# A change to a kernel

A Trainium2 kernel in Tile. Each change is traced through the code before it is run; then its result is given, and at the end why.

## The inputs

From the reference program:

~~~python
D_MODEL = 1024
BATCH = 1
SEQ = 512
DEPTH = 2
GRID_W = 64
CTX_LEN = 256
FNET_GROUPS = 4
FNET_GROUP_DIM = 128
FNET_WIDTH = FNET_GROUPS * FNET_GROUP_DIM
NA_HEADS = 8
NA_HEAD_DIM = 64
NA_WIDTH = NA_HEADS * NA_HEAD_DIM
NA_KH = 8
NA_KW = 16
NA_SCALE = NA_HEAD_DIM ** -0.5
MLA_HEADS = 8
MLA_Q_LORA = 256
MLA_KV_LORA = 128
MLA_NOPE_DIM = 64
MLA_ROPE_DIM = 32
MLA_V_DIM = 64
MLA_WIDTH = MLA_HEADS * MLA_V_DIM
MLA_SCALE = (MLA_NOPE_DIM + MLA_ROPE_DIM) ** -0.5
ATTN_BLOCK = 128
ROPE_BASE = 10000.0
N_BRANCH = 3
BRANCH_DIM = 512
FFN_HIDDEN = -(-8 * D_MODEL // (3 * 256)) * 256
NORM_EPS = 1e-5
DEEPNORM_ALPHA = (2 * DEPTH) ** 0.25
DEEPNORM_BETA = (8 * DEPTH) ** -0.25
IN_SIZES = (FNET_WIDTH, NA_WIDTH, NA_WIDTH, NA_WIDTH, MLA_Q_LORA, MLA_KV_LORA, MLA_ROPE_DIM, N_BRANCH * D_MODEL)
IN_DIM = int(sum(IN_SIZES))
IN_OFFSETS = [int(v) for v in np.cumsum(IN_SIZES)[:-1]]
DEPTH_2 = 1
HEAD_DIM = 64
BLOCK = 128
SWA_Q_HEADS = 8
SWA_KV_HEADS = 2
WINDOW = 128
def setup_inputs(seed=0):
    out = dict(first_inputs(seed))
    for name, value in second_inputs(seed + 1).items():
        if name != "x":
            out[name + "_2"] = value
    return out
def setup_inputs(seed=0):
    import zlib
    import numpy as np
    out = dict(_drawn_inputs(seed))
    spreads = {}
    factors = {'mla_q_norm_g': 8.0,
     'mla_kv_norm_g': 8.0,
     'w_qr': 3.197,
     'na_rpb': 8.0,
     'lru_ba_2': 27.328,
     'lru_bx_2': 6.132,
     'b_router_group_2': 4.522,
     'b_router_expert_2': 8.0}
    for name, (base, spread) in spreads.items():
        noise = np.random.default_rng([zlib.crc32(name.encode()), seed]).standard_normal(out[name].shape)
        drawn = base * np.exp(spread * noise) if base else spread * noise
        out[name] = jnp.asarray(drawn.astype(out[name].dtype))
    for name, factor in factors.items():
        out[name] = (out[name] * factor).astype(out[name].dtype)
    return out
~~~

## The kernel

This version passes the check below. Parts that the changes do not touch are left out, as marked.

~~~python
from contextlib import contextmanager
import numpy as np
import concourse.bass as bass
import concourse.tile as tile
from concourse import mybir
from concourse._compat import with_exitstack
F32 = mybir.dt.float32
F16 = mybir.dt.float16
BF16 = mybir.dt.bfloat16
I32 = mybir.dt.int32
U32 = mybir.dt.uint32
AF = mybir.ActivationFunctionType
# ... lines 13 to 15 left out
D = 1024
KD = 8
NL = 512
NCX = 256
# ... lines 20 to 26 left out
HI, LO = 0, 1
WS = 64.0
AS = 8.0
# ... lines 30 to 33 left out
CW = 64.0
# ... lines 35 to 48 left out
class Net:
    def __init__(self, ctx, tc, I, out):
        self.ctx, self.tc, self.nc, self.I, self.out = ctx, tc, tc.nc, I, out
# ... lines 52 to 54 left out
        self.xp = ent(tc.tile_pool(name="xp", bufs=1))
        self.sm = ent(tc.tile_pool(name="sm", bufs=2))
        self.wst = ent(tc.tile_pool(name="wst", bufs=4))
        self.w16 = ent(tc.tile_pool(name="w16", bufs=8))
        self.wmod = ent(tc.tile_pool(name="wmod", bufs=2))
# ... lines 60 to 63 left out
    def open_x(self):
        self.xpool = self.tc.tile_pool(name="xres", bufs=1, side="right", reuse_waits="tile")
        xp = self.xpool.__enter__()
# ... lines 67 to 82 left out
        nc, cp, I = self.nc, self.cp, self.I
# ... lines 84 to 100 left out
    def split(self, w, src, n, pool=False):
        nc = self.nc
        nc.scalar.activation(w[:, HI], src, AF.Copy, scale=WS)
        if pool:
            nc.gpsimd.tensor_scalar(src, src, WS, 0.0, op0=ALU.mult, op1=ALU.add)
            nc.gpsimd.tensor_tensor(w[:, LO], src, w[:, HI], op=ALU.subtract)
            return
        nc.vector.scalar_tensor_tensor(w[:, LO], src, WS, w[:, HI], ALU.mult, ALU.subtract)
    def load_w(self, ap, nk, ncol, dest=None):
        n = nk * ncol
        assert n <= 1056
        st = self.wst.tile([128, 1056], F32, tag="wst", name="wst")
        self.nc.sync.dma_start(st[:, :n].rearrange("p (k c) -> p k c", k=nk), ap)
        if dest is None:
            w = self.w16.tile([128, 2, 1056], F16, tag="w16", name="w16")
            self.split(w[:, :, :n], st[:, :n], n)
            return w[:, :, :n].rearrange("p t (k c) -> p t k c", k=nk)
        self.nc.scalar.activation(dest[:, HI], st[:, :n].rearrange("p (k c) -> p k c", k=nk), AF.Copy, scale=WS)
        self.nc.vector.scalar_tensor_tensor(dest[:, LO], st[:, :n].rearrange("p (k c) -> p k c", k=nk), WS,
                                            dest[:, HI], ALU.mult, ALU.subtract)
        return dest
    def mm3(self, outs, lhs, rhs, first=True, last=True):
        mm = self.nc.tensor.matmul
        n = len(lhs)
        for k in range(n):
            s, e = first and k == 0, last and k == n - 1
            for j, o in enumerate(outs):
                mm(o, lhs[k][HI], rhs[j][k][HI], start=s, stop=False)
            for j, o in enumerate(outs):
                mm(o, lhs[k][HI], rhs[j][k][LO], start=False, stop=False)
            for j, o in enumerate(outs):
                self.last_mm = mm(o, lhs[k][LO], rhs[j][k][HI], start=False, stop=e)
    def hilo(self, dst, src, scale):
        nc = self.nc
        nc.scalar.activation(dst[0], src, AF.Copy, scale=scale)
        nc.vector.scalar_tensor_tensor(dst[1], src, scale, dst[0], ALU.mult, ALU.subtract)
# ... lines 137 to 218 left out
        st = fetch(0)
# ... lines 220 to 252 left out
    def mod_cols(self, row, g, cols, bias, mod):
        nc = self.nc
        pt = self.one()
# ... lines 256 to 298 left out
        nc, I = self.nc, self.I
# ... lines 300 to 326 left out
    def ln_pool(self, name):
        with self.tc.tile_pool(name=name, bufs=2, reuse_waits="tile") as self.lp:
# ... lines 329 to 331 left out
        ps = self.one()
# ... lines 333 to 342 left out
        st = self.lp.tile([128, 512], F32, tag="row", name="lnst", bufs=1)
# ... lines 344 to 347 left out
    def ln_chunk(self, x, t0, n, apply, between=None):
# ... lines 349 to 356 left out
        more = ()
        for r, op in ((mu[:, :n], ALU.subtract), (rs, ALU.mult)):
            for k in range(0, KD, 2):
                xs = x[:, k:k + 2, t0:t0 + n]
                nc.vector.tensor_tensor(xs, xs, r[:, None, :].to_broadcast([128, 2, n]), op=op)
            if between and op == ALU.subtract:
                more = (between(x, t0, n, rs),)
        apply(x, t0, n, *more)
    def mod_apply(self, x, t0, n, a, G, B, m, al, save=True, share=False):
# ... lines 366 to 380 left out
        def residual():
            for kt in range(KD):
                xs = x[:, kt, t0:t0 + n]
# ... lines 384 to 393 left out
    def new_a(self):
        self.aL = self.xp.tile([128, 2, KD, NL], F16, tag="aL", name="aL")
        self.aC = self.xp.tile([128, 2, KD, NCX], F16, tag="aC", name="aC")
    def run(self):
        I, v, tc = self.I, self.v, self.tc
# ... lines 399 to 406 left out
        with tc.tile_pool(name="lnin", bufs=2) as lp:
            with tc.tile_pool(name="wmod0", bufs=8) as self.wmod:
# ... lines 409 to 423 left out
        for l in range(DEPTH):
# ... lines 425 to 427 left out
            if not self.last:
# ... lines 429 to 431 left out
                pool = tc.tile_pool(name="ln20", bufs=2, side="right", reuse_waits="tile")
                self.lp = pool.__enter__()
                with tc.tile_pool(name="mvs", bufs=1, side="right", reuse_waits="tile") as self.mv:
# ... lines 435 to 457 left out
    def spans(self, ps, ctx=None, rows=slice(0, 128)):
# ... lines 459 to 462 left out
    def mixer(self, mod):
        nc, tc, I, l, v = self.nc, self.tc, self.I, self.l, self.v
        T = NL if self.last else NT
        self.T = T
        with tc.tile_pool(name=f"mix{l}", bufs=1, reuse_waits="tile") as mp:
# ... lines 468 to 471 left out
            with tc.tile_pool(name=f"fn{l}", bufs=1, reuse_waits="tile") as fp:
                self.fnet(fp, yf)
            with tc.tile_pool(name=f"na{l}", bufs=2, reuse_waits="tile") as ap:
# ... lines 475 to 486 left out
            with tc.tile_pool(name=f"mq{l}", bufs=1, reuse_waits="tile") as qp:
                lat = self.mla_latents(qp)
                with tc.tile_pool(name=f"ml{l}", bufs=2, reuse_waits="tile") as ap:
# ... lines 490 to 504 left out
            with tc.tile_pool(name=f"so{l}", bufs=1, reuse_waits="tile") as op, self.ln_pool(f"ln1{l}"):
# ... lines 506 to 509 left out
                wx = op.tile([128, 4, 2, KD, 128], F16, name="wo")
                wo = [self.load_w(I["w_out"][l, :, 128 * b:128 * b + 128].rearrange("(k p) c -> p k c", p=128), KD, 128,
                                  wx[:, b - 4] if b >= 4 else None) for b in range(KD)]
                self.held = []
                for x, a, t0, n, m, y0 in self.chunks():
                    rhs = [[(self.pair(k)[:, HI, y0:y0 + n], self.pair(k)[:, LO, y0:y0 + n]) for k in range(KD)]]
                    for k0 in (0, 4):
                        ps = self.big()
                        for q in range(4):
                            w = wo[k0 + q]
                            self.mm3([ps[:, 256 * q:256 * q + 256]], [(w[:, HI, k], w[:, LO, k]) for k in range(KD)],
# ... lines 521 to 528 left out
    def branch(self, b, yT, blk, split=False):
        nc, I, l, T = self.nc, self.I, self.l, self.T
        ys = [yT[:, :, :, 0:NL]] + ([] if self.last else [yT[:, :, :, NL:NT]])
        st = {}
        def gate(m):
            kt = 2 * blk + m
            if m == 0:
                st["w"] = self.load_w(I["w_branch"][l, b, :, 256 * blk:256 * blk + 256].rearrange(
                    "(k p) c -> p k c", p=128), 4, 256)
            wg = self.load_w(self.w_cols(2464 + 1024 * b + 128 * kt, 128), KD, 128)
# ... lines 539 to 542 left out
        def proj(m):
# ... lines 544 to 552 left out
            if split:
                s = self.pair(kt)
                self.hilo((s[:, 0], s[:, 1]), self.acc[:, kt + 1], 0.5 * AS * INV)
# ... lines 556 to 559 left out
    def spread(self, fills, work, n0, n1):
        n = n1 - n0
        for i, f in enumerate(work):
            fills.setdefault(n0 + i * n // len(work), []).append(f)
# ... lines 564 to 576 left out
    def fnet(self, fp, yT):
        nc, I, T = self.nc, self.I, self.T
        ctx = not self.last
        W = T + (2 if ctx else 1)
# ... lines 581 to 589 left out
        for g in range(4):
            w = self.load_w(self.w_cols(128 * g, 128), KD, 128)
# ... lines 592 to 594 left out
            nc.scalar.activation(f, ps[:, :T], AF.Copy, scale=1.0 / WS)
            z = fp.tile([128, W], F32, tag="fz32", name="fz32", bufs=2)
# ... lines 597 to 607 left out
            h = fp.tile([128, 2, W], F16, tag="fz", name="fz", bufs=4)
            self.hilo((h[:, 0], h[:, 1]), z, 1.0)
            fz.append(h)
        if self.late:
            self.late[0]()
        for g in range(4):
            h = fz[g]
            ps = self.big()
            for i in range(T // 128):
                odd = (i // 2 if i < 4 else i) % 2
                c, k = slice(128 * i, 128 * i + 128), slice(128 * odd, 128 * odd + 128)
                self.mm3([ps[:, c]], [(h[:, HI, c], h[:, LO, c])], [[(cd[:, HI, k], cd[:, LO, k])]])
            self.mm3([ps[:, T:W]], [(cd[:, HI, 0:128], cd[:, LO, 0:128])], [[(h[:, HI, T:W], h[:, LO, T:W])]])
            pt = fp.tile([128, 2, T], F16, tag="fp", name="fp", bufs=2)
            self.hilo((pt[:, 0], pt[:, 1]), ps[:, :T], 1.0 / CS)
# ... lines 623 to 628 left out
            for j, (t0, m, mat) in enumerate(((0, 2, cn), (512, 1, cc)) if ctx else ((0, 2, cn),)):
                nk = 128 * m + 1
                py = self.one()
                for o, c in ((0, slice(0, nk)), (128 * m, slice(nk, 256 * m))):
                    q = [slice(t0 + o + 128 * i, t0 + o + 128 * i + 128) for i in range(m)]
                    self.mm3([py[:, c]], [(pt[:, HI, k], pt[:, LO, k]) for k in q],
# ... lines 635 to 643 left out
                if m == 2:
                    parts = ((0, 252, slice(8, 260), slice(511, 259, -1)), (252, 3, slice(1, 4), slice(7, 4, -1)))
                    nc.vector.tensor_copy(y[:, 0:5:4], cp[:, 255:257])
                else:
                    parts = ((0, 127, slice(513, 640), slice(767, 640, -1)),)
# ... lines 649 to 652 left out
            self.hilo((yT[:, 0, g], yT[:, 1, g]), y, 1.0)
# ... lines 654 to 656 left out
    def turn_rows(self, pool, P, nh, ntile):
        nc = self.nc
        n = nh * ntile * 128
        p16 = pool.tile([128, 2, n], F16, tag="p16", name="p16", bufs=2)
# ... lines 661 to 663 left out
        hi, lo = (p16[:, t].rearrange(pat, **kw) for t in (HI, LO))
        nc.scalar.activation(hi, P, AF.Copy)
        nc.vector.tensor_tensor(lo, P, hi, op=ALU.subtract)
        for t in (HI, LO):
            nc.sync.dma_start_transpose(out=ph[:, t].rearrange("p (b q) -> p b q", q=128), in_=p16[:, t])
        return ph
    def times_v(self, ph, nh, ntile, vs, O):
        for h in range(nh):
            lhs, rhs = [], []
            for j in range(ntile):
                o = 128 * (ntile * h + j)
                lhs.append((ph[:, HI, o:o + 128], ph[:, LO, o:o + 128]))
                rhs.append(vs(h, j))
            self.mm3([O(h)], lhs, [rhs])
# ... lines 678 to 685 left out
    def finish_pair(self, O, y, dst):
        self.nc.tensor.transpose(O[:, 256:384], y.rearrange("p h d -> p (h d)"), self.ident)
        self.hilo(dst, O[:, 256:384], 1.0)
    def project_v(self, vt, w, tiles, ncol):
        ps = self.big()
        i0, ni = tiles[0], len(tiles)
        for i in tiles:
            a, c = (self.aL, 128 * i) if i < 4 else (self.aC, 128 * (i - 4))
            lhs = [(a[:, HI, k, c:c + 128], a[:, LO, k, c:c + 128]) for k in range(KD)]
            rhs = [(w[:, HI, k], w[:, LO, k]) for k in range(KD)]
            self.mm3([ps[:, 256 * (i - i0):256 * (i - i0) + ncol]], lhs, [rhs])
        src = ps.rearrange("p (i c) -> p i c", c=256)[:, :ni, :ncol]
        self.hilo((vt[:, 0, i0:i0 + ni], vt[:, 1, i0:i0 + ni]), src, 1.0 / WS)
    def na_prep(self, ap, pr, out):
        nc, I, l, T = self.nc, self.I, self.l, self.T
        SC = 0.125 / (AS * AS)
        c0 = 128 * pr
        st = {}
        def make_q():
            wq = self.load_w(self.w_cols(512 + c0, 128), KD, 128)
# ... lines 706 to 708 left out
            self.hilo((q[:, 0], q[:, 1]), ps[:, :T], 1.0 / WS)
        def make_k():
            wk = self.load_w(self.w_cols(1024 + c0, 128), KD, 128)
# ... lines 712 to 714 left out
            self.hilo((k[:, 0], k[:, 1]), ps[:, :NT], 1.0 / WS)
        def make_v(part):
            if part == 0:
                st["wv"] = self.load_w(self.w_cols(1536 + c0, 128), KD, 128)
# ... lines 719 to 731 left out
    def na(self, ap, yT, pr, pre):
        SC = 0.125 / (AS * AS)
        out = [self.na_unit(ap, pre, pr, i, (yT[:, 0, pr, 128 * i:128 * i + 128], yT[:, 1, pr, 128 * i:128 * i + 128]),
                            SC) for i in range(4)]
        if not self.last:
            for i in range(2):
                t = NL + 128 * i
                out.append(self.ctx_unit(ap, pre, pr, i, (yT[:, 0, pr, t:t + 128], yT[:, 1, pr, t:t + 128]), SC))
        return out
    def na_unit(self, ap, pre, pr, i, dst, SC):
# ... lines 742 to 746 left out
        tq = slice(128 * i, 128 * i + 128)
        for h in range(2):
            r = slice(64 * h, 64 * h + 64)
            lhs = [(q[r, HI, tq], q[r, LO, tq])]
            for o, c in ((0, m0), (256, NL)):
                self.mm3([Sv[:, h, o:o + 256]], lhs, [[(k[r, HI, c:c + 256], k[r, LO, c:c + 256])]])
# ... lines 753 to 767 left out
        def vs(h, j):
            c = slice(64 * h, 64 * h + 64)
# ... lines 770 to 787 left out
    def ctx_unit(self, ap, pre, pr, i, dst, SC):
# ... lines 789 to 795 left out
        tq = slice(NL + 128 * i, NL + 128 * i + 128)
        for h in range(2):
            qh, kh = qk[h]
            self.mm3([Sv[:, h]], [(qh[:, HI, tq], qh[:, LO, tq])], [[(kh[:, HI, NL:NT], kh[:, LO, NL:NT])]])
# ... lines 800 to 805 left out
        def vs(h, j):
            c = slice(64 * h, 64 * h + 64)
# ... lines 808 to 813 left out
    def mla_latents(self, qp):
        nc, tc, I, l, T = self.nc, self.tc, self.I, self.l, self.T
# ... lines 816 to 821 left out
        pool = tc.tile_pool(name=f"mlp{l}", bufs=1, reuse_waits="tile")
        pp = pool.__enter__()
        def normed(ps_list, nt, dst, g):
            pm = self.big()
            raw = []
            for j, ps in enumerate(ps_list):
# ... lines 828 to 835 left out
                raw.append(c)
# ... lines 837 to 839 left out
            for j, c in enumerate(raw):
                nc.vector.scalar_tensor_tensor(c[:, :nt], c[:, :nt], g[:, j:j + 1], rs, ALU.mult, ALU.mult)
                self.hilo((dst[:, 0, j], dst[:, 1, j]), c[:, :nt], 1.0)
        ps_q = []
        for m in range(2):
            w = self.load_w(self.w_cols(2048 + 128 * m, 128), KD, 128)
            ps = self.big()
            self.dense(w, self.acts(), range(KD), None, 0, outs=self.spans(ps))
            ps_q.append(ps)
        normed(ps_q, T, cqn, gq)
        w = self.load_w(self.w_cols(2304, 128), KD, 128)
        ps = self.big()
        self.dense(w, self.acts(True), range(KD), None, 0, outs=self.spans(ps, True))
        normed([ps], NT, ckn, gkv)
        w = self.load_w(I["w_kr"][l].rearrange("(k p) c -> p k c", p=128), KD, 64)
        ps = self.big()
        lhs = [(w[:, HI, k], w[:, LO, k]) for k in range(KD)]
        rhs = [[(a[:, HI, k], a[:, LO, k]) for k in range(KD)] for a in self.acts(True)]
        self.mm3(self.spans(ps, True, slice(0, 64)), lhs, rhs)
# ... lines 859 to 861 left out
        self.hilo((krn[:, 0], krn[:, 1]), kr, 1.0)
        pool.__exit__(None, None, None)
        return cqn, ckn, krn
    def mla_prep(self, ap, pr, out, cqn, ckn, krn):
        nc, I, l, T = self.nc, self.I, self.l, self.T
        st = {}
        def make_kv():
            wkv = self.load_w(I["w_ukv"][l, pr][:, None], 1, 256)
            pk = self.big()
            self.mm3(self.spans(pk, True), [(wkv[:, HI, 0, 0:128], wkv[:, LO, 0, 0:128])],
                     [[(ckn[:, HI, 0, 0:NL], ckn[:, LO, 0, 0:NL])], [(ckn[:, HI, 0, NL:], ckn[:, LO, 0, NL:])]])
            st["k"] = []
            for h in range(2):
                kh = ap.tile([96, 2, NT], F16, tag="kh", name="kh", bufs=4)
                self.hilo((kh[0:64, 0], kh[0:64, 1]), pk[64 * h:64 * h + 64, :NT], 1.0 / WS)
                nc.gpsimd.dma_start(kh[64:96], krn)
                st["k"].append(kh)
            vt = st["v"] = ap.tile([128, 2, 6, 128], F16, tag="vm", name="vm")
            pv = self.big()
            for i in range(6):
                t = slice(128 * i, 128 * i + 128)
                self.mm3([pv[:, t]], [(ckn[:, HI, 0, t], ckn[:, LO, 0, t])],
                         [[(wkv[:, HI, 0, 128:256], wkv[:, LO, 0, 128:256])]])
            self.hilo((vt[:, 0], vt[:, 1]), pv[:, :NT].rearrange("p (i c) -> p i c", c=128), AS / WS)
        def make_q(h):
            if h == 0:
                st["w"] = self.load_w(I["w_q"][l, :, 256 * pr:256 * pr + 256].rearrange("(k p) c -> p k c", p=128), 2,
# ... lines 889 to 895 left out
            nc.scalar.activation(q32[0:64], pq[0:64, :NL], AF.Copy, scale=1.0 / WS)
            self.rope(q32[64:96], pq[64:96, :NL], pq[96:128, :NL], 64, 1.0 / WS)
            self.hilo((qh[:, 0, :NL], qh[:, 1, :NL]), q32, 1.0)
            if not self.last:
                self.hilo((qh[:, 0, NL:], qh[:, 1, NL:]), pq[0:96, NL:NT], 1.0 / WS)
            st["q"].append(qh)
# ... lines 902 to 904 left out
    def mla(self, ap, yT, pr, pre):
# ... lines 906 to 911 left out
        if not self.last:
            for i in range(2):
                t = NL + 128 * i
                out.append(self.ctx_unit(ap, pre, pr, i, (yT[:, 0, pr, t:t + 128], yT[:, 1, pr, t:t + 128]), SC))
        return out
    def rope(self, dst, x, xs, p0, scale):
        nc = self.nc
        nc.vector.tensor_tensor(xs, xs, self.ctab[p0 + 32:p0 + 64], op=ALU.mult)
        nc.vector.scalar_tensor_tensor(dst, x, scale, self.ctab[p0:p0 + 32], ALU.mult, ALU.mult)
        nc.vector.scalar_tensor_tensor(dst, xs, scale, dst, ALU.mult, ALU.add)
    def mla_head(self, ap, pre, pr, i, h, sh, dst, SC):
# ... lines 923 to 926 left out
        tq = slice(128 * i, 128 * i + 128)
        qh, kh = qk[h]
        S = self.big()
        self.mm3([S[:, 0:NL], S[:, NL:NT]], [(qh[:, HI, tq], qh[:, LO, tq])],
# ... lines 931 to 939 left out
        c = slice(64 * h, 64 * h + 64)
# ... lines 941 to 945 left out
    def ffn(self, S2, mod):
        nc, tc, I, l, T, v = self.nc, self.tc, self.I, self.l, self.T, self.v
        parts = (8, 8, 6)
        K1, KL = sum(parts[:-1]), parts[-1]
        with tc.tile_pool(name=f"ff{l}", bufs=1, reuse_waits="tile") as fp:
            hs = []
            wr = fp.tile([128, 2, KL, D], F16, name="wr")
            segs = [slice(0, NL)] + ([] if self.last else [slice(NL, NT)])
            for blk in range(KF):
                c = slice(128 * blk, 128 * blk + 128)
                wg = self.load_w(I["w_ffn_gate"][l, :, c].rearrange("(k p) c -> p k c", p=128), KD, 128)
                pg = self.big()
                wu = self.load_w(I["w_ffn_up"][l, :, c].rearrange("(k p) c -> p k c", p=128), KD, 128)
# ... lines 959 to 971 left out
                nc.vector.scalar_tensor_tensor(t, t, 0.5 * AS * INV * INV, pu[:, :T], ALU.mult, ALU.mult)
                h = fp.tile([128, 2, T], F16, tag="h", name="h", bufs=10)
                nc.scalar.copy(h[:, 0], t)
                nc.vector.tensor_tensor(h[:, 1], t, h[:, 0], op=ALU.subtract)
                hs.append(h)
# ... lines 977 to 979 left out
                if blk + 1 in (parts[0], K1):
                    k0 = 0 if blk + 1 == parts[0] else parts[0]
                    kn = blk + 1 - k0
                    for kt in range(KD):
                        w = self.load_w(I["w_ffn_down"][l, 128 * k0:128 * (k0 + kn), 128 * kt:128 * kt + 128].rearrange(
# ... lines 985 to 988 left out
                        self.mm3(self.spans(ps), lhs, rhs)
# ... lines 990 to 998 left out
            for b in range(KL):
                k = K1 + b
                self.load_w(I["w_ffn_down"][l, 128 * k:128 * k + 128, None, :], 1, D, wr[:, :, b:b + 1])
            for x, a, t0, n, m, y0 in self.chunks():
                for hh in range(2):
                    ps = self.big()
                    for q in range(4):
                        kt = 4 * hh + q
                        c = slice(128 * kt, 128 * kt + 128)
                        lhs = [(wr[:, HI, k, c], wr[:, LO, k, c]) for k in range(KF - K1)]
                        rhs = [(hs[K1 + k][:, HI, y0:y0 + n], hs[K1 + k][:, LO, y0:y0 + n]) for k in range(KF - K1)]
                        self.mm3([ps[:, 256 * q:256 * q + 256]], lhs, [rhs])
# ... lines 1011 to 1039 left out
        ps = self.one()
# ... lines 1041 to 1043 left out
    def natural(self, x, t0, n, v):
# ... lines 1045 to 1056 left out
        for kt in range(KD):
# ... lines 1058 to 1061 left out
            nc.scalar.copy(hi, cols(t))
            nc.vector.tensor_tensor(lo, cols(t), hi, op=ALU.subtract)
    def mod2(self):
        nc, I = self.nc, self.I
        cp = self.bp2 = self.ctx.enter_context(self.tc.tile_pool(name="b2", bufs=1, reuse_waits="tile"))
        self.rows = {g: cp.tile([128, 512], F32, name=f"mrow{g}") for g in (1, 2)}
        self.rd = self.tc.dram_tile([4, D], F32, name="mod_rows")
        self.modB = cp.tile([128, 48, 1], F32, name="mod2")
        self.bg = self.modvec_sums(I["w_mod_2"], (2,), self.v("b_mod2"), self.modB,
                                   lambda: [self.xp.tile([128, 2, 1024], F32, tag="aC", name="mv2")[:, 0]],
                                   keep=self.rows)
    def mod2_end(self):
        nc, tc, I, cp = self.nc, self.tc, self.I, self.bp2
        self.Am = self.affine("Am", self.v("norm_mix"), None, self.modB, 0, 1, 1)
        self.hd = tc.dram_tile([NL, D], F32, name="h_rows")
        self.yd = tc.dram_tile([2 * NL, D], F32, name="y_rows")
# ... lines 1078 to 1081 left out
    def router_consts(self):
        nc, I, cp = self.nc, self.I, self.bp2
        st = cp.tile([128, KD, 20], F32, name="rst")
# ... lines 1085 to 1087 left out
        ps = self.one()
# ... lines 1089 to 1094 left out
        nc.vector.tensor_tensor(st, st, G.to_broadcast([128, KD, 20]), op=ALU.mult)
        self.wr = cp.tile([128, 2, KD, 20], F16, name="wr")
        self.split(self.wr, st, KD * 20)
# ... lines 1098 to 1105 left out
    def mod_rows(self):
        nc, I = self.nc, self.I
        b = self.sm.tile([128, 512], F32, tag="mrow", name="bmrow", bufs=1)
        for g in (1, 2):
# ... lines 1110 to 1113 left out
            if g == 1:
                nc.vector.tensor_scalar(h, h, INV, None, op0=ALU.mult)
                nc.vector.tensor_scalar(r[64:128], r[64:128], AS, None, op0=ALU.mult)
            else:
                nc.gpsimd.dma_start(b, I["bmod_rows"][2])
                nc.vector.tensor_scalar(h, h, 1.0, AS, op0=ALU.add, op1=ALU.mult)
# ... lines 1120 to 1123 left out
    def bcast_rows(self, lp, tp):
        nc, I = self.nc, self.I
        bc = []
        for i in range(4):
            t = self.wmod.tile([128, D], F32, tag="wmod", name="brow") if i < 2 else \
                (tp, lp)[i - 2].tile([128, D], F32, name=f"brow{i}", bufs=1)
            nc.sync.dma_start(t, self.rd[i].partition_broadcast(128))
            bc.append(t)
        self.nfin = lp.tile([128, D], F32, name="nfin")
# ... lines 1133 to 1154 left out
        return u
    def second(self):
        nc, tc, I, cp = self.nc, self.tc, self.I, self.cp
        with tc.tile_pool(name="sb", bufs=1, reuse_waits="tile") as bp:
            with tc.tile_pool(name="lru", bufs=1, side="right", reuse_waits="tile") as rp:
                yT = self.hybrid(bp, rp, self.a2)
        with tc.tile_pool(name="fin", bufs=1, reuse_waits="tile") as lp:
            self.moe(lp, yT)
    def out_proj(self, lp, op, yT):
# ... lines 1164 to 1170 stand in the diff
            ps = self.big()
            for js in parts:
                self.mm3([ps[:, j:j + 512] for j in js], [(yT[:, HI, k, c], yT[:, LO, k, c]) for k in range(KD)],
                         [[(w[:, HI, j:j + 512], w[:, LO, j:j + 512]) for w in wo] for j in js])
            return ps
        ss = op.tile([128, 4, 2], F32, name="oss")
        ms = op.tile([128, 4], F32, name="oms")
        self.rl = lp.tile([128, 4], F32, name="orl")
        ps0 = project(0, ((0, 512),))
        for i in range(4):
# ... lines 1181 to 1183 left out
            (nc.vector.tensor_copy if i % 2 else nc.scalar.copy)(xn[:, i], ps)
        ps = ps0
        for i in range(4):
            c = slice(128 * i, 128 * i + 128)
            nxt = project(i + 1, ((0, 512),) if i < 2 else ((0,), (512,))) if i < 3 else None
            t = op.tile([128, D], F32, tag="ot", name="ot")
            pt = self.big()
            for h in range(2):
                f = slice(512 * h, 512 * h + 512)
                ks = slice(4 * h, 4 * h + 4)
                nc.vector.tensor_tensor(t[:, f], ps[:, f], self.gm[:, f], op=ALU.mult)
                nc.vector.tensor_tensor(xn[:, i, f], xn[:, i, f], t[:, f], op=ALU.add)
                for k in range(4 * h, 4 * h + 4):
                    nc.tensor.transpose(pt[:, 128 * k:128 * k + 128], xn[:, i, 128 * k:128 * k + 128], self.ident)
                self.hilo((aT[:, 0, ks, c], aT[:, 1, ks, c]), pt[:, f].rearrange("p (k t) -> p k t", k=4), AS)
# ... lines 1199 to 1202 left out
            r = slice(0 if i == 1 else i, i + 1)
            n = r.stop - r.start
            nc.vector.tensor_tensor(ms[:, r], ss[:, r, 0], ss[:, r, 1], op=ALU.add)
            nc.vector.tensor_scalar(ms[:, r], ms[:, r], 1.0 / D, EPS2, op0=ALU.mult, op1=ALU.add)
            rs = self.rsqrt(ms[:, r], [128, n], op, f"osr{i}")
            nc.vector.tensor_scalar(self.rl[:, r], rs, INV, None, op0=ALU.mult)
            for m in range(n):
                j = r.start + m
                h = op.tile([128, D], F32, tag="oh", name="oh")
# ... lines 1212 to 1233 left out
    def hybrid(self, bp, rp, a):
        nc, tc, I = self.nc, self.tc, self.I
        w2 = I["w_in_2"]
        def wload(c0, n):
            return self.load_w(w2[:, c0:c0 + n].rearrange("(k p) c -> p k c", p=128), KD, n)
        def pair(c0, n=2, early=False):
            ps = self.big()
            ws = [wload(c0 + 128 * m, 128) for m in range(n)]
            for c in (slice(0, 32), slice(32, 64)) if early else (slice(0, 64),):
                for m, w in enumerate(ws):
                    t = lambda x: x.rearrange("p (r c) -> p r c", r=8)[:, :, c] if early else x
                    self.mm3([t(ps[:, 512 * m:512 * m + 512])], [(w[:, HI, k], w[:, LO, k]) for k in range(KD)],
                             [[(t(a[:, HI, k]), t(a[:, LO, k])) for k in range(KD)]])
            return ps
        def tokens(c0, widths):
            ps = self.big()
            o = 0
            for n in widths:
                w = wload(c0 + o, n)
                for i in range(4):
                    c = slice(128 * i, 128 * i + 128)
                    self.mm3([ps[:, 256 * i + o:256 * i + o + n]], [(a[:, HI, k, c], a[:, LO, k, c]) for k in range(KD)],
# ... lines 1256 to 1258 left out
        qA = self.xp.tile([128, 2, 4, 512], F16, tag="aC", name="qA")
# ... lines 1260 to 1270 left out
        nc.vector.tensor_scalar(og, self.v("out_gain"), AS, None, op0=ALU.mult)
        def queries(b, **k):
            ps = pair(256 * b, **k)
            self.hilo((qA[:, 0, 2 * b:2 * b + 2], qA[:, 1, 2 * b:2 * b + 2]), ps.rearrange("p (m t) -> p m t", m=2),
                      1.0 / WS)
        nc.vector.memset(xb, 0.0)
        ps = pair(640, early=True)
        nc.scalar.activation(xb[:, :, 3:515], ps.rearrange("p (m t) -> p m t", m=2), AF.Copy, scale=INV)
        ps = pair(896, early=True)
# ... lines 1280 to 1286 left out
        self.hilo((vA[:, 0], vA[:, 1]), tok[:, :, 0:128], 1.0 / WS)
# ... lines 1288 to 1295 left out
        ps = pair(512, 1)
        self.hilo((kA[:, 0], kA[:, 1]), ps[:, :512], 1.0 / WS)
        def two(c0, t):
            ps = pair(c0)
            self.hilo((t[:, 0], t[:, 1]), ps.rearrange("p (m t) -> p m t", m=2), 1.0 / WS)
        def values():
            tok = tokens(1664, (128, 128))
            self.hilo((vC[:, 0], vC[:, 1]), tok, 1.0 / WS)
        with tc.tile_pool(name="att", bufs=2, reuse_waits="tile") as ap:
            self.nph = HH
            units = self.swa(ap, qA, kA, vA, yA, ss)
            prep, more = self.fox(ap, qC, kC, vC, lf, yC, ss)
# ... lines 1308 to 1310 left out
            for u in range(3, 14):
                fills.setdefault(u, []).append(step)
            for u in range(13, 13 + 6):
                fills.setdefault(u, []).append(lambda: next(heads(), None))
            heads = lambda: out.get("heads") or out.setdefault("heads", self.normed_heads(bp, yA, ss[:, 0:4], out["yT"], 0, og))
            self.pipeline(units + more, fills, DH)
# ... lines 1317 to 1323 left out
    def rg_lru(self, rp, xb, gb, out, og):
        nc, I, v = self.nc, self.I, self.v
        cw, cb = v("conv_w"), v("conv_b")
        half = lambda: self.wmod.tile([128, 1024], F32, tag="wmod", name="half").rearrange("p (m t) -> p m t", m=2)
        xc = half()
# ... lines 1329 to 1335 left out
        self.hilo((xh[:, 0], xh[:, 1]), xc, AS)
        wl = self.load_w(I["w_lru"], 4, 128)
# ... lines 1338 to 1342 left out
        for g in range(2):
            ps = self.big()
            t = rp.tile([128, 2, 512], F32, name=f"gate{g}")
            for m in range(2):
                o = ps[:, 512 * m:512 * m + 512]
                i = 2 * g + m
                self.mm3([o], [(wl[:, HI, i], wl[:, LO, i])], [[(xh[:, HI, m], xh[:, LO, m])]])
                nc.scalar.activation(t[:, m], o, AF.Tanh, scale=0.5 * INV, bias=hb[:, i:i + 1])
            gates.append(t)
# ... lines 1352 to 1360 left out
        t2 = half()
# ... lines 1362 to 1399 left out
    def swa(self, ap, qA, kA, vA, yA, ss):
        nc, I = self.nc, self.I
        SC = 0.125 / (AS * AS)
# ... lines 1403 to 1408 left out
        def unit(n, j0):
            w = 256 if n else 128
            k0 = 128 * (n - 1) if n else 0
            q = slice(128 * n, 128 * n + 128)
# ... lines 1413 to 1415 left out
            for j in range(2):
                for h in range(2):
                    r = slice(64 * h, 64 * h + 64)
                    self.mm3([Sv[:, h, j, :w]], [(qA[r, HI, j0 + j, q], qA[r, LO, j0 + j, q])],
# ... lines 1420 to 1440 left out
            nc.vector.tensor_scalar(sums, sums, AS, None, op0=ALU.mult)
# ... lines 1442 to 1453 left out
    def fox(self, ap, qC, kC, vC, lf, yC, ss):
        nc, I = self.nc, self.I
        SC = 0.125 / (AS * AS)
# ... lines 1457 to 1463 left out
        st = {}
        def prep():
# ... lines 1466 to 1473 left out
            t = self.xp.tile([128, 7, 512], F32, tag="aL", name="ck")
# ... lines 1475 to 1487 left out
        def unit(n, ps):
            w = 128 * n + 128
            nh = 2 * len(ps)
            q = slice(128 * n, 128 * n + 128)
            S = self.big()
            Sv = S.rearrange("p (h c) -> p h c", h=2)
            for i, p in enumerate(ps):
                c = slice(w * i, w * i + w)
                for h in range(2):
                    r = slice(64 * h, 64 * h + 64)
                    self.mm3([Sv[:, h, c]], [(qC[r, HI, p, q], qC[r, LO, p, q])],
                             [[(kC[r, HI, p, :w], kC[r, LO, p, :w])]], last=False)
                    nc.tensor.matmul(Sv[:, h, w * i + w - 128:w * i + w], ib, mb, start=False, stop=True)
            for i, p in enumerate(ps):
                c = slice(w * i, w * i + w)
# ... lines 1503 to 1518 left out
            nc.vector.tensor_scalar(sums[:, :nh], sums[:, :nh], AS, None, op0=ALU.mult)
# ... lines 1520 to 1532 left out
    def router(self, mp, a):
        nc, I = self.nc, self.I
# ... lines 1535 to 1539 left out
        ps = self.one()
        pv = ps[:, :128].rearrange("p (i c) -> p i c", c=32)[:, :, :20]
        for i in range(4):
            c = slice(128 * i, 128 * i + 128)
            self.mm3([pv[:, i]], [(a[:, HI, k, c], a[:, LO, k, c]) for k in range(KD)],
# ... lines 1545 to 1577 left out
    def router_weights(self, mp, pad, top, o1, w, spread):
# ... lines 1579 to 1593 left out
        nc.vector.scalar_tensor_tensor(sm[:, 2], sm[:, 2], CW, sm[:, 0], ALU.mult, ALU.mult)
# ... lines 1595 to 1597 left out
        nc, I = self.nc, self.I
# ... lines 1599 to 1601 left out
        ps = self.one()
# ... lines 1603 to 1646 left out
    def slots(self, ep, items):
# ... lines 1648 to 1653 left out
                for i in range(4):
                    nc.tensor.matmul(ps[:, 2 * k:2 * k + 2], M[:, i], vals[:, i, c0:c0 + 2], start=i == 0, stop=i == 3)
            return ps[:, 0:2 * n].rearrange("p (k c) -> p k c", c=2)
        for place, _ in items:
            M = ep.tile([128, 4, 128], F16, tag="eM", name="eM", bufs=4)
            nc.vector.tensor_tensor(M, self.iotah[:, None, :].to_broadcast([128, 4, 128]),
                                    place[:, :, None].to_broadcast([128, 4, 128]), op=ALU.is_equal)
            Ms.append(M)
        ix = ep.tile([128, 4, 2], U32, tag="eix", name="eix", bufs=6)
        nc.vector.tensor_scalar(ix[:, :n], gather(0), OOB, None, op0=ALU.add)
# ... lines 1664 to 1670 stand in the diff
        ind = ep.tile([128, 4, 4, 16], F32, tag="eind", name="eind", bufs=1)
        nc.vector.tensor_scalar(ind[:, 0], self.xt, float(m), None, op0=ALU.is_equal)
        nc.vector.tensor_tensor(ind[:, 1], ind[:, 0], self.pl, op=ALU.mult)
        r = ep.tile([128, 4, 4], F32, tag="er", name="er", bufs=2)
        nc.vector.tensor_reduce(r[:, 0], ind[:, 1], AX.X, ALU.add)
        v = ep.tile([128, 4, 4], F32, tag="exv", name="exv", bufs=2)
        for c in range(4):
            nc.vector.tensor_tensor(ind[:, 1 + c % 3], ind[:, 0], self.vals[:, :, :, c], op=ALU.mult)
            nc.vector.tensor_reduce(v[:, :, c], ind[:, 1 + c % 3], AX.X, ALU.add)
        vals = ep.tile([128, 4, 4], F16, tag="exh", name="exh", bufs=2)
        nc.vector.tensor_copy(vals, v)
        place = ep.tile([128, 4], F16, tag="exp", name="exp", bufs=2)
        nc.vector.tensor_copy(place, r[:, 0])
        q = ep.tile([128, 3, 16], F32, tag="eq", name="eq", bufs=1)
# ... lines 1685 to 1687 left out
        e = ep.tile([128, 1], F32, tag="ee", name="ee", bufs=1)
        nc.vector.tensor_reduce(e, q[:, 2], AX.X, ALU.add)
        ei = ep.tile([128, 1], I32, tag="ei", name="ei", bufs=2)
        nc.vector.tensor_copy(ei, e)
        return place, vals, ei
    def load_expert(self, e, b, st):
        nc, I = self.nc, self.I
        if b == 4 or b == 5:
            nc.sync.dma_start(st, self.of_expert(I["w_down"], e, 128 * (b - 4), 128))
            return st
        v = st.rearrange("p (k g c) -> p k g c", k=2, g=2)
# ... lines 1699 to 1716 stand in the diff
        return w[bass.ds(e, 1), r0:r0 + n, :].rearrange("a k c -> (a k) c")
    def expert_no(self, ei):
        return self.nc.values_load(ei[0:1, 0:1], engines=(mybir.EngineType.SP,), min_val=0, max_val=15)
    def fetch(self, n, ix):
        hg = self.hg[n % 4]
        self.nc.gpsimd.indirect_dma_start(
            out=hg, out_offset=None, in_=self.hd, in_offset=bass.IndirectOffsetOnAxis(ap=ix[:, 0:1], axis=0),
            bounds_check=NL - 1, oob_is_err=False)
        return hg
    def turn(self, ep, hg):
        nc = self.nc
        hT = ep.tile([128, 2, KD, 128], F16, tag="ehT", name="ehT", bufs=2)
        pt = self.big()
        for k in range(KD):
            nc.tensor.transpose(pt[:, 128 * k:128 * k + 128], hg[:, 128 * k:128 * k + 128], self.ident)
        self.hilo((hT[:, 0], hT[:, 1]), pt.rearrange("p (k t) -> p k t", k=KD), 1.0)
        return hT
    def expert_up(self, ep, hT, W):
        nc = self.nc
        pg = self.one()
        self.mm3([pg], [(hT[:, HI, k], hT[:, LO, k]) for k in range(KD)],
                 [[(W[k // 2][:, HI, k % 2], W[k // 2][:, LO, k % 2]) for k in range(KD)]])
        t = ep.tile([128, 256], F32, tag="et", name="et", bufs=2)
        nc.scalar.activation(t, pg[:, 0:256], AF.Tanh, scale=0.5 * INV)
        nc.vector.scalar_tensor_tensor(t, t, 1.0, pg[:, 0:256], ALU.add, ALU.mult)
        nc.vector.scalar_tensor_tensor(t, t, 0.5 * AS * INV * INV, pg[:, 256:512], ALU.mult, ALU.mult)
        return t
    def expert_down(self, ep, t, W, ix, ws):
        nc = self.nc
# ... lines 1746 to 1757 stand in the diff
            out=self.yd, out_offset=bass.IndirectOffsetOnAxis(ap=ix[:, 1:2], axis=0), in_=y, in_offset=None,
            bounds_check=2 * NL - 1, oob_is_err=False)
        for o in self.scat:
            self.tc.declare_no_dep(st.ins, o.ins, reason="rows of other pairs")
        self.scat.append(st)
# ... lines 1763 to 1775 stand in the diff
            with tc.tile_pool(name="moe", bufs=1, reuse_waits="tile") as ep:
                self.experts(ep, xn, W0)
    def experts(self, ep, xn, W0):
        nc, tc = self.nc, self.tc
        hg = self.bp2.tile([128, 4, D], F32, tag="x2", name="hg")
        nc.gpsimd.memset(hg, 0.0)
        self.hg = [hg[:, i] for i in range(4)]
        self.ey = self.xp.tile([128, 2, D], F32, tag="aC", name="ey")
        self.scat = []
        steps = self.dispatch(ep)
        next(steps)
        N = 16 + NX
        ix, ws, W, T = {}, {}, {}, {}
        hT = {}
        rows = {}
        def prepare_slots(ns):
            items = []
            for n in ns:
                if n < 16:
                    items.append((self.V[:, :, n], self.vals[:, :, n]))
                else:
                    place, vals, rows[n] = self.extra(ep, n - 16)
                    items.append((place, vals))
            g = self.slots(ep, items)
            ix.update(zip(ns, next(g)))
            return lambda: ws.update(zip(ns, next(g)))
        more = [self.bp2.tile([128, 4, D], F32, tag="a", name="wsa"), self.xp.tile([128, 4, D], F32, tag="aL", name="wsb")]
        self.more = [t[:, k] for t in more for k in range(4)]
        hgs = {}
        more = []
        for ns in ((0,), (1, 2, 3)):
            more.append(prepare_slots(ns))
# ... lines 1808 to 1814 stand in the diff
        next(steps)
        for n in range(N):
            if (n + 2) % 4 == 0 and n + 2 < N:
                prepare_slots(range(n + 2, min(n + 6, N)))()
            if n + 2 < N:
                hgs[n + 2] = self.fetch(n + 2, ix[n + 2])
            if 0 < n < N - 1:
                hT[n + 1] = self.turn(ep, hgs[n + 1])
                W[n + 1] = self.expert_weights(n + 1, n + 1 if n + 1 < 16 else self.expert_no(rows[n + 1]))
            T[n] = self.expert_up(ep, hT[n], W[n])
            if n:
                self.expert_down(ep, T[n - 1], W[n - 1], ix[n - 1], ws[n - 1])
        self.expert_down(ep, T[N - 1], W[N - 1], ix[N - 1], ws[N - 1])
        extra = nc.values_load(self.nx[0:1, 0:1], min_val=0, max_val=7)
        with tc.If(extra > NX):
            for m in range(NX, 7):
                place, vals, row = self.extra(ep, m)
                (ixm,), (wsm,) = self.slots(ep, [(place, vals)])
                h = self.turn(ep, self.fetch(m, ixm))
                Wm = self.expert_weights(N + m, self.expert_no(row))
                self.expert_down(ep, self.expert_up(ep, h, Wm), Wm, ixm, wsm)
        self.fy = self.bp2.tile([128, 2, 2, D], F32, tag="a", name="fy")
        ss = ep.tile([128, 4], F32, name="fss")
# ... lines 1838 to 1844 left out
        for i in range(0, 4, 2):
            s = ss[:, i:i + 2]
            nc.vector.tensor_scalar(s, s, 1.0 / D, EPS2, op0=ALU.mult, op1=ALU.add)
            rs = self.rsqrt(s, [128, 2], ep, "fr")
# ... lines 1849 to 1860 left out
def _constants():
# ... lines 1862 to 1883 left out
    ab = np.where((dist >= 0) & (dist < 128), -slopes[:, None, None] * dist * (8.0 * AS * AS), NEG)
# ... lines 1885 to 1907 left out
def prepare(i):
# ... lines 1909 to 1946 left out
    qa = w[:, :512].reshape(D, 2, 4, 64).transpose(0, 2, 1, 3).reshape(D, 512)
    o["w_in_2"] = np.concatenate([qa, w[:, 512:640], w[:, 768:1024], w[:, 1024:1280], w[:, 1280:1536], w[:, 1536:1792],
                                  w[:, 1792:2048], w[:, 640:768], w[:, 2048:2052]], 1)
    o["w_mod_2"], o["w_out_2"] = f["w_mod_2"][0], f["w_out_2"][0]
# ... lines 1951 to 1960 left out
    for g, n in enumerate(("lru_wa_2", "lru_wx_2")):
        for b in range(8):
            r = slice(32 * (b % 4), 32 * (b % 4) + 32)
# ... lines 1964 to 1966 left out
def kernel(**inputs):
# ... lines 1968 to 1971 left out
    I = {k: nc.dram_tensor(f"in_{k}", a.shape, mybir.dt.from_np(a.dtype), kind="ExternalInput").ap()
         for k, a in arrays.items()}
    out = nc.dram_tensor("out_0", (NL, D), F32, kind="ExternalOutput").ap()
# ... lines 1975 to 1977 left out
    return r.results[0]["out_0"].reshape(1, NL, D)
~~~

## The check

Each version is built for the chip and then run in the instruction-level simulator with its race detector on. The run must end, and the outputs must be finite and agree with the reference within bounds. A version can fail by a data race, a semaphore race, a deadlock, NaN or inf, wrong values, a read of memory that it has not written, or a refusal by the build. The simulator fills memory that was never written with NaN and refuses most reads of bytes that still belong to an earlier tile. Tile gives a tile its slot at its first write; tiles of one tag take their slots in the order in which the code first writes them, while other ready work may be reordered; a deadlock over slots is found when the kernel is built. The race detector takes semaphore waits and drains, with what follows from them, as order. Queue order serves between TensorE's matmuls and transposes, except in the row-tile case below; on another engine it does not order a compute instruction's write after an earlier compute instruction's read, whatever the distance. It also counts as data races, when nothing orders them, two engines on one PSUM bank and 32-partition quadrant, reads included; two matmuls from different row tiles of one tiling mode into one bank and quadrant; and two Pool instructions in which different Q7 cores both read or both write the same 16 partitions, the cores being counted from each operand's start partition. A wait on an engine's compute instruction covers its earlier compute instructions. Most reads of SBUF or PSUM bytes last written under another tensor's name are refused, padding included.

## Change 1, to the kernel above

~~~diff
--- before.py
+++ after.py
@@ -1164,7 +1164,10 @@
         nc = self.nc
         xn = self.xn = lp.tile([128, 4, D], F32, name="xn")
         self.bcast_rows(lp, op)
-        wo = [self.load_w(self.I["w_out_2"][128 * k:128 * k + 128, None, :], 1, D)[:, :, 0] for k in range(KD)]
+        spare = lambda: self.wdn.tile([128, 1024], F32, tag="wdn", name="wdn").bitcast(F16).rearrange(
+            "p (t k c) -> p t k c", t=2, k=1)
+        wo = [self.load_w(self.I["w_out_2"][128 * k:128 * k + 128, None, :], 1, D, spare() if k >= 4 else None)[:, :, 0]
+              for k in range(KD)]
         aT = self.aT = self.xp.tile([128, 2, KD, NL], F16, tag="aL", name="a3")
         def project(i, parts):
             c = slice(128 * i, 128 * i + 128)
@@ -1664,7 +1667,7 @@
         yield [ix[:, k] for k in range(n)]
         ws = ep.tile([128, 4], F32, tag="ews", name="ews", bufs=6)
         nc.vector.tensor_reduce(ws[:, :n], gather(2), AX.X, ALU.add)
-        nc.vector.tensor_scalar(ws[:, :n], ws[:, :n], 1.0 / (CW * AS * WS), None, op0=ALU.mult)
+        nc.vector.tensor_scalar(ws[:, :n], ws[:, :n], 1.0 / (CW * AS), None, op0=ALU.mult)
         yield [ws[:, k:k + 1] for k in range(n)]
     def extra(self, ep, m):
         nc = self.nc
@@ -1699,18 +1702,26 @@
         for g, n in enumerate(("w_gate", "w_up")):
             nc.sync.dma_start(v[:, :, g], self.of_expert(I[n], e, 256 * b, 256).rearrange("(k p) c -> p k c", p=128))
         return st
-    def split_expert(self, b, st, p16):
-        w = p16.tile([128, 2, 1056], F16, tag="w16", name="w16")[:, :, :1024]
-        self.split(w, st, 1024, b == 5)
-        return w.rearrange("p t (k c) -> p t k c", c=512 if b < 4 else 1024)
+    def split_expert(self, st):
+        w = self.w16.tile([128, 2, 1056], F16, tag="w16", name="w16")[:, :, :1024]
+        self.split(w, st, 1024)
+        return w.rearrange("p t (k c) -> p t k c", c=512)
+    def down_stage(self):
+        k = self.ndown % 6
+        self.ndown += 1
+        if k < 4:
+            return self.wdn.tile([128, 1024], F32, tag="wdn", name="wdn")
+        return self.more[k + 2]
     def expert_weights(self, n, e):
         out = []
-        for b in range(6 if n else 4):
-            k = self.nblk % 15 if n else 4
+        for b in range(4):
+            k = self.nblk % 13 if n else 4
             st = self.more[k - 7] if k > 6 else self.stage[k > 3].tile([128, 1056], F32, tag="wst", name="wst")[:, :1024]
             self.nblk += n > 0
-            out.append(self.split_expert(b, self.load_expert(e, b, st), self.half[n % 2 == 0 and b < 4]))
-        return out
+            out.append(self.split_expert(self.load_expert(e, b, st)))
+        return out + self.down_weights(e) if n else out
+    def down_weights(self, e):
+        return [self.load_expert(e, b, self.down_stage()) for b in (4, 5)]
     def of_expert(self, w, e, r0, n):
         if isinstance(e, int):
             return w[e, r0:r0 + n, :]
@@ -1746,12 +1757,12 @@
         pt = self.one()
         for k in range(2):
             nc.tensor.transpose(pt[:, 128 * k:128 * k + 128], t[:, 128 * k:128 * k + 128], self.ident)
-        h = ep.tile([128, 2, 2, 128], F16, tag="eh", name="eh", bufs=2)
-        self.hilo((h[:, 0], h[:, 1]), pt[:, 0:256].rearrange("p (k t) -> p k t", k=2), 1.0)
+        h = ep.tile([128, 2, 128], F32, tag="eh", name="eh", bufs=2)
+        nc.scalar.copy(h, pt[:, 0:256].rearrange("p (k t) -> p k t", k=2))
         ps = self.big()
-        self.mm3([ps[:, 0:512], ps[:, 512:1024]], [(h[:, HI, k], h[:, LO, k]) for k in range(2)],
-                 [[(W[4 + k][:, HI, 0, c], W[4 + k][:, LO, 0, c]) for k in range(2)]
-                  for c in (slice(0, 512), slice(512, 1024))])
+        for k in range(2):
+            for c in (slice(0, 512), slice(512, 1024)):
+                nc.tensor.matmul(ps[:, c], h[:, k], W[4 + k][:, c], start=k == 0, stop=k == 1)
         y = self.ey[:, len(self.scat) % 2]
         nc.vector.scalar_tensor_tensor(y, ps, ws, self.gf, ALU.mult, ALU.mult)
         st = nc.gpsimd.indirect_dma_start(
@@ -1763,13 +1774,10 @@
     def moe(self, lp, yT):
         nc, tc = self.nc, self.tc
         with tc.tile_pool(name="wxs", bufs=3, reuse_waits="tile") as xs, \
-                tc.tile_pool(name="wxh", bufs=4, reuse_waits="tile") as x16:
-            self.stage, self.half = (self.wst, xs), (self.w16, x16)
-            self.nblk = 0
+                tc.tile_pool(name="wdn", bufs=4, reuse_waits="tile") as self.wdn:
+            self.stage = (self.wst, xs)
+            self.nblk = self.ndown = 0
             W0 = self.expert_weights(0, 0)
-            st = self.xp.tile([128, 2, D], F32, tag="aC", name="wdown")
-            for k in range(2):
-                W0.append(self.load_expert(0, 4 + k, st[:, k]))
             with tc.tile_pool(name="op", bufs=2, reuse_waits="tile") as op:
                 self.out_proj(lp, op, yT)
             xn = self.xn
@@ -1808,7 +1816,7 @@
             n = ns[0]
             hgs[n] = self.fetch(n, ix[n])
             hT[n] = self.turn(ep, hgs[n])
-            W[n] = self.expert_weights(n, n) if n else W0[:4] + [self.split_expert(b, W0[b], self.w16) for b in (4, 5)]
+            W[n] = self.expert_weights(n, n) if n else W0 + self.down_weights(0)
         next(steps)
         for f in more:
             f()
~~~

### Trace

1. The diff, hunk by hunk.
- `out_proj`: blocks k = 4..7 of `wo` go to tag `wdn`, a [128,1024] F32 tile viewed as F16, instead of `w16`.
- `slots`: the weight scale loses the factor WS.
- `split_expert` / `expert_weights`: four split blocks, always in `w16`; staging is modulo 13 instead of 15; blocks 4 and 5 become raw F32, through `down_stage` modulo 6.
- `expert_down`: `eh` becomes F32 [128,2,128]; four F32 matmuls replace `mm3`.
- `moe`: pool `wxh` (4 F16 tiles) becomes `wdn` (4 F32 tiles); the `aC` tile `wdown` goes away.
- `experts`: `W[0]` is `W0 + self.down_weights(0)`.

2. Shapes of the spare view. 1024 F32 elements are 4096 bytes, so 2048 F16 elements; `"p (t k c) -> p t k c", t=2, k=1` gives c = 1024. `load_w` with nk = 1 writes `dest[:, HI]` as [128,1,1024] on ScalarE and `dest[:, LO]` on VectorE, and both sources are st[:, :1024] viewed as [128,1,1024]. Then `[:, :, 0]` leaves [128,2,1024], which `project` slices as `w[:, HI, j:j+512]`. Both halves are fully written before any matmul, under the same tile's name. Whether the tile object offers `bitcast` is not printed; tiles do take `.rearrange` directly elsewhere.

3. `w16`, 8 slots. `expert_weights(0, 0)` takes four. `wo` k = 0..3 takes four, eight in all. Can `W[1]` get slots? `wo`'s last reader is `project(3)`, which stands in `out_proj`, before `experts`, so four slots come free with no need of W0. At trip n = 1, `W[2]` needs four; W0's last reader is now `expert_up(0)` in trip 0, because `expert_down` only touches W[4] and W[5]. At trip n in general, `W[n+1]` follows `expert_up(n-1)`, while W[n] holds the other four. At the last trip, n = N-1, nothing new is loaded. In the `If`, each `Wm` finds the earlier tiles finished. No cycle results: every release needed stands earlier in the code.

4. `wdn`, 4 slots. The four spare tiles of `wo` end with `project(3)`. `down_weights(0)`: ndown 0, 1, two wdn tiles. W[1]: ndown 2, 3, two more. W[2]: k = 4, 5, `self.more[6]` and `self.more[7]`. W[3], loaded in trip 2: ndown 6, 7, so k = 0, 1, wdn again; it needs W[0]'s pair back, whose last reader `expert_down(T[0], ...)` is in trip 1. W[4] in trip 3 needs W[1]'s pair, read by `expert_down` in trip 2. W[5] in trip 4 rewrites more[6..7], read for expert 2 in trip 3. Three experts per cycle, with loads one ahead and the down projection one behind, fits exactly. The `If` continues the counter after `expert_down(T[N-1])`, so again all readers are earlier.

5. Do the staging blocks collide with more[6..7]? `k = self.nblk % 13`: k 0..3 is `wst` (4 slots), k 4..6 is `xs` (3 slots), k 7..12 is `more[0..5]`. W[1] uses 0..3, W[2] uses 4..7, W[3] uses 8..11, W[4] uses 12, 0, 1, 2. Index 5 is the highest staged entry, disjoint from 6 and 7. For n = 0, k is 4 four times, so four xs tiles pass through three slots; each is freed by its split. `self.more` is assigned before the `for ns` loop, and index 0 of the counter does not reach it in W[0] or W[1], so the name exists in time.

6. When are `wsb`'s bytes (tag `aL`) first taken? Now by W[2]'s down blocks in trip 1. Under the old count, W[2] had blocks 6..11, and block 11 was `more[4]`, also in `wsb`. So it is the same trip. The previous `aL` tile is `a3`; its router reads are in left-out calls, but that order against W[2] has not moved. Each slice is wholly DMA-written (128 × 1024) before a read.

7. Removal of `wdown`. `ey` is the next `aC` tile, and nothing printed between reads `wdown` except the old split, also removed. The old `st` loads and their waits go together. `self.half` is used in no printed line any more.

8. Operand rules in `expert_down`. `h[:, k]` is [128,128] F32 in SBUF, written wholly by `nc.scalar.copy` from the PSUM transposes. `W[4 + k][:, c]` is [128,512] F32, either wdn or more. Both operands are F32. Each output is 512 fp32, which the Trainium skill's PSUM page gives as one bank. Does start clear a live group? Order is (k0,c0), (k0,c1), (k1,c0), (k1,c1): start falls on c0's bank once and c1's bank once, and the two are different banks, so the accumulations on k = 1 find their bits set.

9. Scale. Earlier, W[4..5] was multiplied by WS = 64 in `split`. `t` carries AS through `0.5 * AS * INV * INV`. So `ps` was AS·WS·y and is now AS·y; `1.0 / (CW * AS)` matches. CW cancels the factor in `router_weights`. All users of `ws`, including the `If`, go through `slots` and `expert_down`, so none keeps the old factor. `expert_up` still sees split blocks with WS. Precision: raw F32 replaces hi/lo F16 triples, no coarser.

10. Register-indexed loads. `expert_no` loads the value on SP only; `load_expert` for b = 4, 5 issues `nc.sync.dma_start`, the SP queue, so the register is on the right engine. The destination [128,1024] equals `of_expert(..., 128, )` rows of D = 1024. For `int` e the slice is direct.

11. Ordering of DMA writes over wdn. Reuse after TensorE reads, and matmul after DMA landing, go through tile dependencies, as do the more slices; no `declare_no_dep` was added. The skill's DMA page says only the full semaphore count means the data landed, which is the wait Tile generates. The Pool-side `split` subtract for b = 5 is gone, removing one engine from the picture.

12. Queue jam? `down_weights(0)` waits on SP for the end of `out_proj`; everything `out_proj` needs from SP (its `wo` loads, `rd` broadcasts) is issued earlier in the code. No later SP load is needed for that release.

13. Space: wxh was 4 × 4224 bytes, wdn is 4 × 4096; `eh` stays 1024 bytes per buffer. No growth. In `split_expert`, c = 512 over 1024 gives k = 2, matching `W[k // 2][:, HI, k % 2]`.

14. Weighing. No place followed to a failure. The riskiest access is the reuse of wdn by W[3] over W[0]'s down blocks, closed by `expert_down(ep, T[n - 1], W[n - 1], ...)` in trip 1. The residue of doubt is the bitcast view and left-out lines using w16. The forecast is a pass.

Verdict before the run: it passes the check (chance of passing: 87 in 100).

### Result

The version passed the check. It also gave the right result on a Trainium2 chip.

## Why change 1 passed

A near version deadlocked:

~~~text
DeadlockException: Deadlock detected!
Tile wsa_25400 (needed by I-25613, InstDMACopy from kernel.py::1700) is waiting for a slot of tag 'a' of pool 'b2' (bufs=1); all of that tag's slots are held by y2T_24086.
Tile w16_24832 (needed by I-24833, InstActivation from kernel.py::103) is waiting for a slot of tag 'w16' (without tag= or offset=, a tile's tag is its name) of pool 'w16' (bufs=8); all of that tag's slots are held by w16_24771, w16_24777, w16_24783, w16_24789, w16_24812, w16_24817, w16_24822, w16_24827.
[cut]
~~~

From that version to this one:

~~~diff
--- before.py
+++ after.py
@@ -1165,5 +1165,8 @@
         xn = self.xn = lp.tile([128, 4, D], F32, name="xn")
         self.bcast_rows(lp, op)
-        wo = [self.load_w(self.I["w_out_2"][128 * k:128 * k + 128, None, :], 1, D)[:, :, 0] for k in range(KD)]
+        spare = lambda: self.wdn.tile([128, 1024], F32, tag="wdn", name="wdn").bitcast(F16).rearrange(
+            "p (t k c) -> p t k c", t=2, k=1)
+        wo = [self.load_w(self.I["w_out_2"][128 * k:128 * k + 128, None, :], 1, D, spare() if k >= 4 else None)[:, :, 0]
+              for k in range(KD)]
         aT = self.aT = self.xp.tile([128, 2, KD, NL], F16, tag="aL", name="a3")
         def project(i, parts):
@@ -1717,5 +1720,7 @@
             self.nblk += n > 0
             out.append(self.split_expert(self.load_expert(e, b, st)))
-        return out + [self.load_expert(e, b, self.down_stage()) for b in (4, 5)]
+        return out + self.down_weights(e) if n else out
+    def down_weights(self, e):
+        return [self.load_expert(e, b, self.down_stage()) for b in (4, 5)]
     def of_expert(self, w, e, r0, n):
         if isinstance(e, int):
@@ -1812,5 +1817,5 @@
             hgs[n] = self.fetch(n, ix[n])
             hT[n] = self.turn(ep, hgs[n])
-            W[n] = self.expert_weights(n, n) if n else W0
+            W[n] = self.expert_weights(n, n) if n else W0 + self.down_weights(0)
         next(steps)
         for f in more:
~~~

The place that could most easily break is the slot count of tag `w16` (bufs=8) while `out_proj` runs. `W0 = self.expert_weights(0, 0)` stands before it and holds four slots until `expert_up(0)`, which needs rows that `out_proj` produces. Eight blocks of `wo` in `w16` would make twelve tiles for eight slots, and `project` needs every block. The new `spare() if k >= 4 else None` keeps `wo` to four, so exactly eight are used.

The near version lacks that line. Its message shows eight held `w16` tiles and a ninth, `w16_24832`, waiting at its first ScalarE write: likely four of W0, four of `wo`, and the fifth `wo` block. The `wsa` wait on `y2T_24086` is likely a consequence, since `project` still has to read `yT`.

The other two hunks belong to the same cure. `wdn` has four slots; W0's two down blocks, loaded early, would leave two for four spare tiles (not run). `W0 + self.down_weights(0)` loads them after `out_proj`. In the passing kernel before the change, W0's blocks went to `x16`, leaving all of `w16` to `wo`.

The deciding rule, from the task's text and the message: a tile waits for a slot of its tag, and a cycle of such waits is refused at build.

The trace in hindsight. The forecast was right. Step 3 decided it: four tiles of W0 plus four of `wo` fill the eight `w16` slots, and `wo` frees its four without W0. Steps 4 and 12 close the companion risk in `wdn`. Step 14 ranked the later reuse of `wdn` by W[3] as the riskiest access; the near run shows that `w16` during `out_proj` was a place where a near version fails. Steps 6 and 7 touch left-out lines and say so only in part; step 12 rests partly on unseen lines of `out_proj`. The result settles the doubt about `bitcast` in step 2 and the left-out `w16` users; the separate chip result also came out right.

To carry over. When a change moves long-lived weights into a shared tag, count the tiles live across the block whose result their first reader needs, for the old tag and for the tag that takes the overflow.
